# A change to a kernel

A Trainium2 kernel in raw Bass. Each change is traced through the code before it is run; then its result is given, and at the end why.

## The inputs

From the reference program:

~~~python
D_MODEL = 1024
BATCH = 1
SEQ = 256
DEPTH = 2
N_MIXERS = 2
N_A = (DEPTH + 1) // 2
N_B = DEPTH // 2
SSM_EXPAND = 2
D_INNER = SSM_EXPAND * D_MODEL
SSM_HEAD_DIM = 64
SSM_HEADS = D_INNER // SSM_HEAD_DIM
SSM_GROUPS = 8
SSM_HPG = SSM_HEADS // SSM_GROUPS
SSM_STATE = 128
CONV_K = 4
CONV_DIM = D_INNER + 2 * SSM_GROUPS * SSM_STATE
SSM_IN_DIM = D_INNER + CONV_DIM + SSM_HEADS
NORM_GROUP = D_INNER // SSM_GROUPS
CHUNK = 128
DT_MIN = 0.001
DT_MAX = 0.1
MLA_HEADS = 16
Q_LORA = 384
KV_LORA = 256
QK_NOPE = 64
QK_ROPE = 32
V_DIM = 64
QK_DIM = QK_NOPE + QK_ROPE
MLA_IN_DIM = Q_LORA + KV_LORA + QK_ROPE
ROPE_THETA = 10000.0
Q_BLOCK = 128
D_FF = 2816
EPS = 1e-6
N_A_LAYERS = DEPTH // 2
N_B_LAYERS = DEPTH - N_A_LAYERS
CONV_WIDTH = 3
N_HEADS = 8
HEAD_DIM = 64
ATT_WIDTH = N_HEADS * HEAD_DIM
RMS_EPS = 1e-6
_drawn_inputs = setup_inputs
def setup_inputs(seed=0):
    out = dict(first_inputs(seed))
    for name, value in second_inputs(seed + 1).items():
        if name != "x":
            out[name + "_2"] = value
    return out
def setup_inputs(seed=0):
    import zlib
    import numpy as np
    out = dict(_drawn_inputs(seed))
    spreads = {}
    factors = {'mla_q_a_norm': 7.234,
     'mla_kv_a_norm': 4.603,
     'mla_q_norm': 7.662,
     'mla_k_norm': 7.533,
     'norm_a_2': 3.686,
     'norm_kv_2': 8.0,
     'norm_b_2': 8.0,
     'norm_f_2': 2.858}
    for name, (base, spread) in spreads.items():
        noise = np.random.default_rng([zlib.crc32(name.encode()), seed]).standard_normal(out[name].shape)
        drawn = base * np.exp(spread * noise) if base else spread * noise
        out[name] = __import__('jax').numpy.asarray(drawn.astype(out[name].dtype))
    for name, factor in factors.items():
        out[name] = (out[name] * factor).astype(out[name].dtype)
    return out
~~~

## The kernel

This version passes the check below. Parts that the changes do not touch are left out, as marked.

~~~python
from contextlib import ExitStack
import numpy as np
import concourse.bass as bass
from concourse import mybir
P = 128
T = 256
TB = T // P
D = 1024
KD = D // P
FF = 2816
KF = FF // P
CW = 256
NC = FF // CW
UNIT = 2048
FIRST = UNIT // 2
RING = 4
DI = 2048
G, R, HP = 8, 4, 64
NH = G * R
# ... lines 20 to 22 left out
QK = NOPE + ROPE
# ... lines 24 to 27 left out
AW = 512
# ... lines 29 to 37 left out
PHASES = ["ffn0", "mamba", "ffn1", "ffn2", "mla", "ffn3", "conv", "stick"]
SSM_NORM, CQ_NORM, NORM_A, NORM_KV, NORM_B = (2 * P + n for n in (32, 48, 53, 61, 69))
def norm_col(i, j):
# ... lines 41 to 52 stand in the diff
    if name[:3] == "ffn":
        return (ffn_norm(int(name[3])),)
    return {"mla": (norm_col(1, 1),)}[name]
def weight_norm(u):
    def first(name):
# ... lines 58 to 65 left out
def unscaled(name):
    return name[:3] == "ffn" or name == "mla"
MAMBA_TURNS = {"dt": 1, "acs": 1, "btok": 1, "xs": 1, "cb": 1, "y": 1, "decay": 0, "state": 0, "g": TB}
SMALLS = 16 * 9
INV_FREQ = (np.float32(1.0) / np.float32(THETA) ** (np.arange(0, ROPE, 2, dtype=np.float32) / np.float32(ROPE)))
WHOLE = 1.5 * 2.0 ** 23
# ... lines 72 to 83 stand in the diff
    return 16 + 4 * s if s < 4 else 4 * (s - 4)
ROUNDS = 12
# ... lines 86 to 113 left out
    for name, first in (("y", 13), ("decay", 12), ("state", 13)):
# ... lines 115 to 118 left out
    last = range(n_u - deep, n_u)
    return [(n, 0) for n in last] + [(n, 1) for n in last]
class Place:
    def __init__(self):
        self.unit = self.split = self.turn = self.high = 0
        self.pair = 0
        self.gate = self.norm = self.sums = self.scaled = 0
        self.square = self.whole = self.pieces = 0
        self.name = self.next = None
    def layers(self):
        for self.name, self.next in zip(PHASES, PHASES[1:] + ["end"]):
            yield self.name
def program(nc, t, out):
# ... lines 132 to 137 stand in the diff
            return ctx.enter_context(nc.semaphore(name))
        def sb(name, shape, dt=F32):
            return ctx.enter_context(nc.sbuf_tensor(name, shape, dt))
        def overlaid(*specs):
            with ExitStack() as inner:
                return [inner.enter_context(nc.sbuf_tensor(*s)) for s in specs]
        decay_rows = nc.dram_tensor("decay_rows", (NH, T), F32).ap()
        raw = sb("raw", [P, RING, UNIT])
        w_hi = sb("w_hi", [P, RING, UNIT], F32R)
        w_lo = sb("w_lo", [P, RING, UNIT], F32R)
        x = sb("x", [P, TB, D])
        xT_hi, xT_lo = overlaid(("xT_hi", [P, KD, T], F32R), ("xT_lo", [P, KD, T], F32R))
        _, t1, _, t2 = overlaid(("_x1", [P, 5 * T], F32), ("t1", [P, 512], F32), ("_x2", [P, 6 * T], F32),
# ... lines 151 to 179 left out
        hT_hi, hT_lo = overlaid(("hT_hi", [P, KF, T], F32R), ("hT_lo", [P, KF, T], F32R))
        BT, CT, Btok, conv, E, xdt, xdtd, state, dtT = overlaid(
# ... lines 182 to 188 left out
        zr1, _, zn0, zr0, _, zn1 = overlaid(
# ... lines 190 to 196 left out
        (sz, _, ys, xsT, off, dtv, dta, dte, dt, ea, dA, nacs, eacs, dend, gss, gms, grs, sz0) = overlaid(
            ("sz", [P, TB, 512], F32), ("_junk", [P, D], F32), ("ys", [P, TB, DI], F32),
            ("xsT", [P, 4, T], F32), ("off", [P, GW], F32), ("dtv", [P, TB, NH], F32), ("dta", [P, TB, NH], F32),
            ("dte", [P, TB, NH], F32), ("dt", [P, TB, NH], F32), ("ea", [P, NH], F32),
            ("dA", [P, TB, NH], F32), ("nacs", [P, TB, NH], F32),
            ("eacs", [P, NH], F32), ("dend", [P, NH], F32), ("gss", [P, TB, G], F32),
# ... lines 203 to 210 left out
        (_, pm, _, pT) = overlaid(
            ("_kv", [P, TB, MH, NOPE + VD + 1], F32), ("pm", [P, 3, 512], F32),
            ("_q1", [P, MH, QK], F32), ("pT", [P, 2, 512], F32))
        (c_sb, g_sb, v_sb, y_sb, _, ct, ft) = overlaid(
            ("c_sb", [P, T], F32), ("g_sb", [P, T], F32), ("v_sb", [P, T], F32), ("y_sb", [P, T], F32),
            ("_xn2", [P, D + TB * D], F32), ("ct", [P, TB, 512], F32), ("ft", [P, 4, T], F32))
        (s_kT, _, s_v, s_qT, s_g, og) = overlaid(
# ... lines 218 to 224 stand in the diff
        sb("region_g", [P, 9024])
        def psum(name, n):
            return ctx.enter_context(nc.psum_tensor(name, [P, n, 512], F32))
        acc = psum("acc", 4)
        tr = psum("tr", 2)
        aux = psum("aux", 2)
# ... lines 231 to 233 left out
        raw_landed = [sem(f"raw_landed{i}") for i in range(RING)]
        hi_ready = sem("hi_ready")
# ... lines 236 to 241 stand in the diff
        tr_read = [sem(f"tr_read{i}") for i in range(2)]
        x_landed = [[sem(f"x_landed{b}{half}") for half in range(2)] for b in range(TB)]
        norms_landed = sem("norms_landed")
        rows_landed = sem("rows_landed")
        cols_ready = sem("cols_ready")
# ... lines 247 to 257 left out
        dve_chain = sem("dve_chain")
# ... lines 259 to 317 left out
        block = ctx.enter_context(nc.Block())
        def bank(p, b):
            return acc[:, 2 * (p % 2) + b, :]
# ... lines 321 to 324 left out
        def acc_free(inst, p, b, n=1):
            inst.then_inc(acc_read[2 * (p % 2) + b], n)
        def turn_done(eng, k, more=0):
            eng.wait_ge(tr_read[k % 2], k // 2 + 1 + more)
        def turn_free(inst, k):
            inst.then_inc(tr_read[k % 2], 1)
# ... lines 331 to 346 left out
        def heads(ap, n):
            return ap.rearrange("p (r l) -> p r l", r=n)
# ... lines 349 to 369 left out
        row_tiles = [(0, 48), (1, 128), (2, NORM_B + 8 - 2 * P), (3, 24)]
        @block.sync
        def _(sp):
# ... lines 373 to 376 left out
            def load(u, pieces, lap=None):
                if lap is not None:
                    sp.wait_ge(lo_ready, lap + (u - RING + 1))
                elif u >= RING:
                    sp.wait_ge(lo_ready, u - RING + 1)
                for dst, src in pieces:
                    sp.dma_start(dst, src).then_inc(raw_landed[u % RING], 16)
# ... lines 384 to 388 left out
            def down_unit(f, u, k0):
                dst = raw[:, u % RING, :].rearrange("p (k n) -> p k n", k=2)
                src = matrix(t["ffn_w_down"][f // 2, f % 2])[:, bass.ds(k0, 2), :]
                return [(dst[:, :, 0:512], src[:, :, 0:512]), (dst[:, :, 512:], src[:, :, 512:])]
            def load_gain():
                if c.next in ("mamba", "conv"):
                    row = t["norm_w"][0, 1] if c.next == "mamba" else t["norm_a_2"][0]
                    sp.dma_start(in_gain[:], across(row, D)).then_inc(gain_landed, 16)
            def ffn(f):
# ... lines 398 to 413 left out
                with sp.Fori(0 if u else 1, NC // 2) as i:
                    for j in range(4):
                        load(u + j, up_unit(f, u + j, j % 2, i * (2 * CW) + j // 2 * CW), 4 * i)
                u += 4 * (NC // 2)
                for j in range(2):
# ... lines 419 to 430 stand in the diff
                    src = matrix(w)[:, k:k + per, c0:c0 + width]
                    a = per // 2
                    load(c.unit, [(dst[:, 0:a], src[:, 0:a]), (dst[:, a:], src[:, a:])])
# ... lines 434 to 476 left out
        def _(pe):
            c = Place()
            def product(o, lh, ll, rh, rl, start, stop, skip=False):
                pe.matmul(o, lh, rh, start=start, stop=False, skip_group_check=skip)
                pe.matmul(o, lh, rl, start=False, stop=False, skip_group_check=skip)
                return pe.matmul(o, ll, rh, start=False, stop=stop, skip_group_check=skip)
            def claim(p, b, more=0):
                acc_done(pe, p - 2, b, more)
            def claim_turn(k, more=0):
                if k >= 2:
                    turn_done(pe, k - 2, more)
# ... lines 488 to 535 left out
            def token_unit(u, p, k0, nk, kt, width, lap=0, tbs=(0, 1), source=(xT_hi, xT_lo), at=0, done=True, mark=None,
# ... lines 537 to 542 left out
                for kk in range(nk):
                    for tb in tbs:
                        ts = slice(tb * P, (tb + 1) * P)
# ... lines 546 to 549 left out
                if done:
                    last.then_inc(unit_used, 1)
                elif mark:
                    last.then_inc(mark, 1)
            def feature_unit(u, p, k0, source=(xT_hi, xT_lo), s0=0):
                pe.wait_ge(lo_ready, u + 1)
# ... lines 556 to 563 left out
                last.then_inc(unit_used, 1)
            def feature_tile(u, p, k0, ft, done=False):
                pe.wait_ge(lo_ready, u + 1)
                for kk in range(4):
                    k = k0 + kk
                    w = slice(kk * 512 + ft * P, kk * 512 + ft * P + P)
                    last = product(bank(p, ft // 2)[:, ft % 2 * T:(ft % 2 + 1) * T], w_hi[:, u % RING, w], w_lo[:, u % RING, w],
# ... lines 571 to 582 stand in the diff
                        ready(n)
                    by_columns = c.next in SCALED and (n, tb) == (n_u - 1, 1)
                    steps = [(kk, nh) for kk in range(2) for nh in range(2)]
                    for kk, nh in sorted(steps, key=lambda s: s[1]) if by_columns else steps:
                        k = 2 * n + kk
                        if k == 0:
                            claim(p + tb, nh)
                        w = slice(kk * D + nh * 512, kk * D + nh * 512 + 512)
                        last = product(bank(p + tb, nh), source[0][:, k, ts], source[1][:, k, ts],
                                       w_hi[:, u % RING, w], w_lo[:, u % RING, w],
                                       k == 0, k == k_tiles - 1)
                        if by_columns and (kk, nh) == (1, 0):
                            last.then_inc(columns_done, 1)
                    if tb:
                        last.then_inc(unit_used, 1)
                    elif n == n_u - 1:
# ... lines 599 to 604 stand in the diff
                    part(n, 1)
                for n, tb in tail_parts(n_u, deep):
                    if (n, tb) == (n_u - 1, 1) and c.next != "end":
                        input_turns(c.next, 0)
# ... lines 609 to 620 left out
            def ffn(f):
# ... lines 622 to 648 left out
                def h_turn(k, lap=0):
                    for tb in range(TB):
                        acc_done(pe, p0 + (k - k0), tb, lap)
                    turn([(ft * T + tb * P, h[:, tb, ft * P:(ft + 1) * P])
                          for ft in range(2) for tb in range(TB)], k, lap)
                with pe.Fori(0, NC // 2) as i:
                    for j in range(2):
# ... lines 656 to 659 left out
                        h_turn(k0 + j, i)
                        token_unit(u + 1, p, 4, 4, KD, 512, lap=4 * i)
                c.unit, c.pair, c.turn = u0 + 2 * NC, p0 + NC, k0 + NC
                if f == 0:
# ... lines 664 to 671 stand in the diff
                def gate_part(quarter, tb):
                    half, second = quarter // 2, quarter % 2
                    token_unit(c.unit + half, c.pair, 2 * quarter, 2, KD, 512, tbs=(tb,), at=FIRST * second,
                               done=tb == 1 and second == 1)
                def dt_part(tb):
                    claim(c.pair + 1, tb)
                    if tb == 0:
                        pe.wait_ge(lo_ready, c.unit + 3)
                    slot, ts = (c.unit + 2) % RING, slice(tb * P, (tb + 1) * P)
# ... lines 681 to 684 left out
                    if tb:
                        last.then_inc(unit_used, 1)
# ... lines 687 to 695 left out
                def small(n, only=None):
                    for name, g in mamba_slots(n):
# ... lines 698 to 708 left out
                        elif name == "acs":
# ... lines 710 to 716 left out
                            end = tr[:, k % 2, (TB + 1) * P:(TB + 1) * P + NH]
# ... lines 718 to 734 left out
                        elif name == "cb":
# ... lines 736 to 740 left out
                            if g < G:
                                if g == 0:
                                    pe.wait_ge(conv_done, 4)
                                for tb in range(TB):
                                    ts = slice(tb * P, (tb + 1) * P)
# ... lines 746 to 798 left out
                def block(u, s, tb, k0, nk, first, last, width, source, at=0, stride=None):
                    pe.wait_ge(lo_ready, u + 1)
                    p, b = mla_bank(s)
                    if first:
                        claim(p0 + p, b)
                    stride = stride or width
                    ts = slice(tb * P, (tb + 1) * P)
                    for kk in range(nk):
                        w = slice(kk * stride + at, kk * stride + at + width)
                        inst = product(bank(p0 + p, b)[:, 0:width], source[0][:, k0 + kk, ts], source[1][:, k0 + kk, ts],
                                       w_hi[:, u % RING, w], w_lo[:, u % RING, w],
                                       first and kk == 0, last and kk == nk - 1)
                    return inst
# ... lines 812 to 1123 left out
        def _(act):
            c = Place()
            linked = [0]
            def link(inst):
                linked[0] += 1
                inst.then_inc(act_chain, 1)
# ... lines 1130 to 1136 stand in the diff
                else:
                    act.wait_ge(raw_landed[u % RING], lap * (32 // RING) + landed[u])
                    act.wait_ge(unit_used, lap + (u - RING + 1))
                norm = weight_norm(u)
# ... lines 1141 to 1146 left out
            def split_to(u):
                while c.split < min(u, n_units):
                    split(c.split)
                    c.split += 1
            def high(dst, at, k, scale, last):
                inst = act.activation(dst, tr[:, k % 2, at:at + P], ACT.Copy, scale=scale)
                if last:
                    inst.then_inc(turn_hi, 1)
            def split_first(u, part):
                if part:
                    act.wait_ge(raw_landed[u], 32)
# ... lines 1158 to 1160 left out
                for half in range(n):
                    at = slice(part * FIRST + half * FIRST // n, part * FIRST + (half + 1) * FIRST // n)
                    act.activation(w_hi[:, u, at], raw[:, u, at], ACT.Copy).then_inc(hi_ready if part else first_hi, 1)
# ... lines 1164 to 1212 left out
            def layer_input():
                for tb in range(TB):
# ... lines 1215 to 1221 left out
                    if tb and c.name in SCALED:
                        split_to(c.unit + 3)
# ... lines 1224 to 1231 stand in the diff
                u0, p0 = c.unit, c.pair
                layer_input() if u0 else opening()
                k0 = c.turn
                split_to(u0 + 4)
                act.wait_ge(rstd_ready, c.norm)
                def gate(n, lap=0):
                    act.wait_ge(unit_used, lap * 4 + (u0 + 2 * n + 2))
                    for tb in range(TB):
                        act.activation(sg[:, tb, :], bank(p0 + n, tb)[:, 0:CW], ACT.Silu,
                                       scale=rstd[:, tb:tb + 1]).then_inc(gated, 1)
                def hidden_high(n, at, lap=0):
                    k = k0 + n
# ... lines 1244 to 1264 stand in the diff
                act.wait_ge(unit_used, c.unit + 2)
                for tb in range(TB):
                    acc_free(act.activation(sz0[:, tb, :], bank(c.pair, tb), ACT.Silu), c.pair, tb)
                for tb in range(TB):
                    if tb:
                        act.wait_ge(unit_used, c.unit + 3)
# ... lines 1271 to 1289 left out
                def small(n):
                    slots = []
# ... lines 1292 to 1294 left out
                    for name, g, k in sorted(slots, key=lambda slot: slot[0] != "decay"):
                        if name == "acs":
# ... lines 1297 to 1299 left out
                            sums = tr[:, k % 2, 0:TB * NH].rearrange("p (b n) -> p b n", b=TB)
# ... lines 1301 to 1397 left out
                split_to(u + 5)
# ... lines 1399 to 1405 stand in the diff
                k0 = c.turn
                split_to(u0 + 4)
                act.wait_ge(rstd_ready, c.norm)
                def read_proj(tb, part):
                    p, b = mla_bank(2 * tb + part)
                    at, width = ((0, 512), (512, 160))[part]
                    if tb:
                        act.wait_ge(unit_used, u0 + 2 + part)
                    else:
                        act.wait_ge(mla_part, 1 + part)
                    acc_free(act.activation(proj[:, tb, at:at + width], bank(p0 + p, b)[:, 0:width], ACT.Copy,
                                            scale=rstd[:, tb:tb + 1]), p0 + p, b)
# ... lines 1418 to 1425 left out
                def latent_high(tb):
                    for j in range(5):
                        k = k0 + MLA_TURNS["p", tb, j // 4]
                        if j % 4 == 0:
                            act.wait_ge(turned, k + 1)
# ... lines 1431 to 1467 left out
                def read_turn(kind, tb, quad):
# ... lines 1469 to 1473 left out
                    else:
                        inst = act.activation(kT[0:QK, 4 * quad:4 * quad + 4, tb * P:(tb + 1) * P], src, ACT.Copy,
                                              scale=kcol[0:QK, :])
                    turn_free(inst, k)
                def exps(r):
                    tb, h0, nh = mla_round(r)
# ... lines 1480 to 1578 left out
            def short_conv():
                layer_input()
                for tb in range(TB):
                    if tb:
                        act.wait_ge(unit_used, c.unit + 2)
# ... lines 1584 to 1587 left out
                for f in range(KD + 1):
                    if f == 1:
                        k = c.turn
                        act.wait_ge(turned, k + 1)
# ... lines 1592 to 1596 left out
                    elif f:
                        p = c.pair + f - 1
                        act.wait_ge(unit_used, c.unit + 2 * f)
                        act.wait_ge(y_ready, f - 1)
                        act.activation(c_sb[:], bank(p, 0)[:, T:2 * T], ACT.Copy)
                        act.activation(g_sb[:], bank(p, 1)[:, T:2 * T], ACT.Silu).then_inc(gate_ready, 1)
                    split_to(c.unit + 2 * f + 4)
                    if f:
                        act.wait_ge(y_ready, f)
# ... lines 1606 to 1612 stand in the diff
                    split_to(c.unit + 4)
                    c.unit += 2
                    act.wait_ge(unit_used, c.unit)
# ... lines 1616 to 1643 left out
                act.wait_ge(unit_used, c.unit)
# ... lines 1645 to 1661 left out
                def out_high(j):
                    act.wait_ge(og_ready, j + 1)
                    act.activation(xT_hi[:, j, :], og[:, j % 2, :], ACT.Copy).then_inc(oT_hi_ready, 1)
                for hd in range(SH):
                    weights(hd)
# ... lines 1667 to 1673 stand in the diff
                act.wait_ge(rope_dve, 1)
                act.activation(sin[:], sin[:], ACT.Sin)
# ... lines 1676 to 1678 left out
                act.activation(strict_b[:], strict[:], ACT.Copy).then_inc(masks_ready, 1)
# ... lines 1680 to 1684 left out
            act.wait_ge(cols_ready, 1)
# ... lines 1686 to 1689 left out
        def _(dve):
            c = Place()
            linked = [0]
            def note(inst):
                linked[0] += 1
                inst.then_inc(dve_chain, 1)
                return linked[0]
            def link(inst):
# ... lines 1698 to 1706 stand in the diff
                    for a, b, n in norm:
# ... lines 1708 to 1713 stand in the diff
                    c.split += 1
            def split_half(u, half):
                at = slice(half * UNIT // 2, (half + 1) * UNIT // 2)
# ... lines 1717 to 1719 left out
                if half:
                    inst.then_inc(lo_ready, 1)
                    c.split = u + 1
            def low(dst, hi, at, k, scale, last):
# ... lines 1724 to 1727 left out
            def input_low(name, tb, halves=(0, 1)):
                for half in halves:
                    c.high += 1
                    dve.wait_ge(turn_hi, c.high)
# ... lines 1732 to 1763 left out
            def result(tb):
                dve.wait_ge(rstd_ready, 2 * c.norm + tb + 1)
# ... lines 1766 to 1773 left out
            def last_sums(scale):
                for n, (tb, nh) in enumerate(((0, 0), (0, 1), (1, 0), (1, 1))):
                    if tb:
                        dve.wait_ge(last_half, nh + 1)
                    else:
                        dve.wait_ge(half_done, c.sums)
                    xs = x[:, tb, 512 * nh:512 * (nh + 1)]
                    acc_free(dve.scalar_tensor_tensor(xs, bank(c.pair + tb, nh), scale, xs, ALU.mult, ALU.add),
# ... lines 1782 to 1794 stand in the diff
                             c.pair + tb, nh)
                if c.next == "end":
                    last_sums(scale)
                else:
                    dve.wait_ge(half_done, c.sums)
                    add(0, 0)
                    add(0, 1)
                    if c.next in SCALED:
                        scale_input(c.next, 0)
                        split_to(c.unit + 2)
                        input_low(c.next, 0, (0,))
                        c.pieces += 1
                        dve.wait_ge(columns_done, c.pieces)
                        add(1, 0)
                        dve.wait_ge(unit_used, c.unit)
                        add(1, 1)
                        input_low(c.next, 0, (1,))
                    else:
                        input_low(c.next, 0)
                        dve.wait_ge(unit_used, c.unit)
                        add(1, 0)
                        add(1, 1)
                c.pair += 2
            def ffn(f):
                u0, p0 = c.unit, c.pair
                layer_input() if u0 else opening()
                k0, h0, g0 = c.turn, c.high, c.gate
                split_to(u0 + 4)
                dve.wait_ge(rstd_ready, 2 * c.norm)
                def hidden(n, lap=0):
                    for tb in range(TB):
                        dve.wait_ge(gated, lap * 4 + (g0 + 2 * n + tb + 1))
# ... lines 1827 to 1829 left out
                def hidden_low(n, at, lap=0):
                    k = k0 + n
                    dve.wait_ge(turn_hi, lap * 2 + (h0 + n + 1))
# ... lines 1833 to 1856 stand in the diff
                c.pair += 2
                p0, u0 = c.pair, c.unit
                split_to(u0 + 3)
                def time_steps(k):
                    dve.wait_ge(turned, k + 1)
# ... lines 1862 to 1873 left out
                def small(n, conv_step=None):
                    for name, g in mamba_slots(n):
# ... lines 1876 to 1879 left out
                        elif name == "cb":
                            cb_turn[0] = k
                            dve.wait_ge(turned, k + 1)
# ... lines 1883 to 1981 left out
                split_to(u + 5)
# ... lines 1983 to 1989 stand in the diff
                k0 = c.turn
                split_to(u0 + 4)
                def latent_low(tb):
                    for j in range(5):
                        if j % 4 == 0:
                            c.high += 1
                            dve.wait_ge(turn_hi, c.high)
# ... lines 1997 to 2052 left out
                def tops(r):
                    tb, h0, nh = mla_round(r)
# ... lines 2055 to 2157 left out
            def short_conv():
                layer_input()
                split_to(c.unit + 4)
                for f in range(KD + 1):
                    if f:
                        p = c.pair + f - 1
                        if f == 1:
                            k = c.turn
                            dve.wait_ge(turned, k + 2)
# ... lines 2167 to 2188 left out
                    if f:
                        dve.wait_ge(yT_hi_ready, f)
                        dve.tensor_tensor(hT_lo[:, f - 1, :], y_sb[:], hT_hi[:, f - 1, :].bitcast(F32), ALU.subtract)\
# ... lines 2192 to 2198 stand in the diff
                    split_to(c.unit + 4)
                    c.unit += 2
                    dve.wait_ge(unit_used, c.unit)
# ... lines 2202 to 2211 left out
                def soft(two):
# ... lines 2213 to 2216 left out
                    dve.tensor_tensor(dst, dst, ln, ALU.add).then_inc(zl_ready, 1)
# ... lines 2218 to 2232 left out
                for j in range(SH // 2):
# ... lines 2234 to 2241 left out
                    inst = dve.tensor_tensor(xT_lo[:, j, :], og[:, j % 2, :], xT_hi[:, j, :].bitcast(F32), ALU.subtract)
                    if j < 2:
                        inst.then_inc(oT_lo_ready, 1)
# ... lines 2245 to 2251 stand in the diff
            def rotation():
                dve.wait_ge(small_landed, SMALLS)
# ... lines 2254 to 2267 left out
            def split_first(u, part):
# ... lines 2269 to 2276 left out
                inst.then_inc(lo_ready if part else first_lo, 1)
# ... lines 2278 to 2297 left out
        def _(pool):
            c = Place()
            linked = [0]
            def link(inst):
                linked[0] += 1
                inst.then_inc(pool_chain, 1)
                pool.wait_ge(pool_chain, linked[0])
# ... lines 2305 to 2459 left out
            def stick():
                norm(by_half=(0, 1))
                norm(by_half=(1,))
            run = {"mamba": mamba, "mla": mla, "conv": short_conv, "stick": stick}
            for name in c.layers():
                if name[:3] == "ffn":
# ... lines 2466 to 2472 stand in the diff
       "ssm_conv_b", "ssm_dt_bias", "ssm_a_log", "ssm_d", "ssm_norm_w", "ssm_w_out", "mla_w_in",
# ... lines 2474 to 2489 left out
~~~

## The check

Each version is built for the chip and then run in the instruction-level simulator with its race detector on. The run must end, and the outputs must be finite and agree with the reference within bounds. A version can fail by a data race, a semaphore race, a deadlock, NaN or inf, wrong values, a read of memory that it has not written, or a refusal by the build. The simulator fills memory that was never written with NaN and refuses most reads of bytes that still belong to an earlier tile.

## Change 1, to the kernel above

~~~diff
--- before.py
+++ after.py
@@ -41,12 +41,27 @@
     return 8 * (3 * i + j)
 def ffn_norm(f):
     return norm_col(f // 2, 2 * (f % 2))
-UNITS_OF = {"ffn": [UNIT] * (2 * NC + KF // 2),
+PAIRED = (2, 4, 6, 8)
+DOWN = KF // 2 + len(PAIRED)
+UNITS_OF = {"ffn": [UNIT] * (2 * NC + DOWN),
             "mamba": [UNIT] * 2 + [KD * NH] + [UNIT] * 22 + [UNIT] * 8,
             "mla": [UNIT] * 2 + [KD * 160] + [3 * 512] * 3 + [UNIT] * 2 + [UNIT] * 4,
             "conv": [UNIT] * 16 + [UNIT] * 4,
             "stick": [UNIT] * 4 + [UNIT] * 4 + [UNIT] * 2}
 SCALED = ("mamba", "conv", "stick")
+def down_order(following):
+    return [0, 1, 2, 3, 4, 5, 6, 8, 7, 9, 10] if following in SCALED else list(range(KF // 2))
+def down_unit_at(order, n):
+    at = order.index(n)
+    return at + sum(m in PAIRED for m in order[:at])
+def made_units():
+    made, u = [], 0
+    for name, following in zip(PHASES, PHASES[1:] + ["end"]):
+        if name[:3] == "ffn":
+            order = down_order(following)
+            made += [u + 2 * NC + down_unit_at(order, n) + 1 for n in order if n in PAIRED]
+        u += len(UNITS_OF[name.rstrip("0123")])
+    return made
 def unit_columns():
     return [n for name in PHASES for n in UNITS_OF[name.rstrip("0123")]]
 def input_norms(name):
@@ -72,12 +87,13 @@
 PI = float(np.float32(3.14159250))
 TWO_PI = (6.28125, 1.93500518798828125e-3, 3.0199159819e-7)
 def landed_counts():
-    counts, slots = [], [0] * RING
+    counts, slots, made = [], [0] * RING, made_units()
     for name in PHASES:
         n = UNITS_OF[name.rstrip("0123")]
         for k in range(len(n)):
             slot = len(counts) % RING
-            slots[slot] += 64 if name == "conv" and k < 2 * KD else 32
+            if len(counts) not in made:
+                slots[slot] += 64 if name == "conv" and k < 2 * KD else 32
             counts.append(slots[slot])
     return counts
 def conv_tile(s):
@@ -132,6 +148,7 @@
     cols_of_unit = unit_columns()
     n_units = len(cols_of_unit)
     landed = landed_counts()
+    made = made_units()
     ctx = ExitStack()
     with ctx:
         def sem(name):
@@ -218,7 +235,11 @@
             ("s_kT", [P, 4, T], F32), ("_xn", [P, D + TB * D], F32), ("s_v", [P, TB, AW], F32),
             ("s_qT", [P, 4, T], F32), ("s_g", [P, 4, T], F32), ("og", [P, 2, T], F32))
         (f_gain,) = overlaid(("f_gain", [P, D], F32))
-        _, in_gain = overlaid(("_g1", [P, 6 * D], F32), ("in_gain", [P, D], F32))
+        _, s_hi, s_lo = overlaid(("_s1", [P, 22 * P], F32), ("s_hi", [P, NC // 2, 4 * P], F32R),
+                                 ("s_lo", [P, NC // 2, 4 * P], F32R))
+        _, s_sum = overlaid(("_s2", [P, 22 * P + NC // 2 * 4 * P], F32), ("s_sum", [P, NC // 2, 4 * P], F32))
+        (part_sum,) = overlaid(("part_sum", [P, 4, 512], F32))
+        _, in_gain = overlaid(("_g1", [P, 8000], F32), ("in_gain", [P, D], F32))
         (_, rows, causal, strict) = overlaid(
             ("_junk2", [P, 2 * D], F32), ("rows", [P, 4, P], F32),
             ("causal", [P, P], F32), ("strict", [P, P], F32))
@@ -236,6 +257,11 @@
         lo_ready = sem("lo_ready")
         unit_used = sem("unit_used")
         half_done = sem("half_done")
+        t_made = sem("t_made")
+        s_made = sem("s_made")
+        s_hi_ready = sem("s_hi_ready")
+        s_lo_ready = sem("s_lo_ready")
+        parts_read = sem("parts_read")
         acc_read = [sem(f"acc_read{i}") for i in range(4)]
         turned = sem("turned")
         turn_hi = sem("turn_hi")
@@ -419,12 +445,11 @@
                     load(u + j, up_unit(f, u + j, j, (NC - 1) * CW))
                 u += 2
                 load_gain()
-                with sp.Fori(0, 2) as i:
-                    for j in range(4):
-                        load(u + j, down_unit(f, u + j, i * 8 + 2 * j), 4 * i)
-                for j in range(8, 11):
-                    load(u + j, down_unit(f, u + j, 2 * j))
-                c.unit = u + 11
+                order = down_order(c.next)
+                for n in order:
+                    at = u + down_unit_at(order, n)
+                    load(at, down_unit(f, at, 2 * n))
+                c.unit = u + DOWN
             def whole(w, k_tiles, per, c0, width):
                 for k in range(0, k_tiles, per):
                     dst = raw[:, c.unit % RING, 0:per * width].rearrange("p (k n) -> p k n", k=per)
@@ -571,12 +596,16 @@
                                    xT_hi[:, k, :], xT_lo[:, k, :], k == 0 and ft % 2 == 0, k == KD - 1, skip=True)
                 if done:
                     last.then_inc(unit_used, 1)
-            def sum_units(source, k_tiles, ready, middle=lambda: None):
+            def sum_units(source, k_tiles, ready, middle=lambda: None, order=None, paired=None):
                 u0, p, n_u = c.unit, c.pair, k_tiles // 2
+                order = order or list(range(n_u))
                 c.unit += n_u
+                if paired:
+                    c.unit += len(PAIRED)
                 c.pair += 2
-                def part(n, tb):
-                    u = u0 + n
+                def part(at, tb):
+                    n = order[at]
+                    u = u0 + (down_unit_at(order, n) if paired else n)
                     ts = slice(tb * P, (tb + 1) * P)
                     if tb == 0:
                         pe.wait_ge(lo_ready, u + 1)
@@ -599,6 +628,9 @@
                         last.then_inc(half_done, 1)
                 deep = 3 if c.next in SCALED else 2
                 for n in range(n_u - deep):
+                    if paired and order[n] in PAIRED:
+                        paired(order[n], u0 + down_unit_at(order, order[n]), p)
+                        continue
                     part(n, 0)
                     if n == 0:
                         middle()
@@ -664,8 +696,44 @@
                     pe.wait_ge(rows_landed, 16 * (len(row_parts) - 1))
                     for tile in row_tiles[1:]:
                         turn_rows(*tile)
+                c.turn += 2
+                def seven(n, u, p):
+                    first, last = n == PAIRED[0], n == PAIRED[-1]
+                    kq, kp = k0 + NC, k0 + NC + 1
+                    def rows(kk, tb):
+                        ts = slice(tb * P, (tb + 1) * P)
+                        return hT_hi[:, 2 * n + kk, ts], hT_lo[:, 2 * n + kk, ts]
+                    def row_sum(j):
+                        at = slice(j * P, (j + 1) * P)
+                        return s_hi[:, n // 2, at], s_lo[:, n // 2, at]
+                    def block(v, j):
+                        at = slice(j * 512, (j + 1) * 512)
+                        return w_hi[:, v % RING, at], w_lo[:, v % RING, at]
+                    pe.wait_ge(lo_ready, u + 1)
+                    turn_done(pe, k0 + n)
+                    pe.wait_ge(s_lo_ready, f * (NC // 2) + n // 2 + 1)
+                    if first and f == 0:
+                        pe.wait_ge(cols_ready, len(row_tiles))
+                    elif first:
+                        pe.wait_ge(parts_read, f)
+                    product(aux[:, 0, :], *rows(0, 0), *block(u, 0), first, last)
+                    product(bank(p, 0), *rows(1, 0), *block(u, 2), False, False)
+                    product(bank(p, 1), *row_sum(3), *block(u, 3), False, False).then_inc(unit_used, 1)
+                    pe.wait_ge(lo_ready, u + 2)
+                    product(aux[:, 1, :], *row_sum(2), *block(u + 1, 2), first, last)
+                    if first:
+                        claim_turn(kq)
+                    inst = product(tr[:, kq % 2, :], *row_sum(1), *block(u + 1, 0), first, last)
+                    if last:
+                        inst.then_inc(turned, 1)
+                    if first:
+                        claim_turn(kp)
+                    inst = product(tr[:, kp % 2, :], *row_sum(0), *block(u + 1, 1), first, last)
+                    if last:
+                        inst.then_inc(turned, 1)
+                    product(bank(p + 1, 0), *rows(1, 1), *block(u + 1, 3), False, False).then_inc(unit_used, 1)
                 sum_units((hT_hi, hT_lo), KF, lambda n: turn_done(pe, k0 + n),
-                          middle=lambda: h_turn(k0 + NC - 1))
+                          middle=lambda: h_turn(k0 + NC - 1), order=down_order(c.next), paired=seven)
             def mamba():
                 pe.wait_ge(consts, 9)
                 pe.wait_ge(masks_ready, 1)
@@ -1130,7 +1198,10 @@
                 act.wait_ge(act_chain, linked[0])
             def split(u, lap=None):
                 n = cols_of_unit[u]
-                if lap is None:
+                if u in made:
+                    act.wait_ge(t_made, made.index(u) + 1)
+                    act.wait_ge(unit_used, u - RING + 1)
+                elif lap is None:
                     act.wait_ge(raw_landed[u % RING], landed[u])
                     if u >= RING:
                         act.wait_ge(unit_used, u - RING + 1)
@@ -1224,8 +1295,8 @@
                 if unscaled(c.name):
                     squares_of_x(0)
                     squares_of_x(1)
-            def sums(k_tiles):
-                c.unit += k_tiles // 2
+            def sums(units):
+                c.unit += units
                 c.pair += 2
                 split_to(c.unit + (1 if c.next in SCALED else 2))
             def ffn(f):
@@ -1244,21 +1315,28 @@
                     act.wait_ge(turned, lap * 2 + (k + 1))
                     act.activation(hT_hi[:, bass.ds(at, 2), :].rearrange("p f t -> p (f t)"), tr[:, k % 2, :],
                                    ACT.Copy).then_inc(turn_hi, 1)
+                def row_sums_high(i):
+                    act.wait_ge(s_made, i + (f * (NC // 2) + 1))
+                    act.activation(s_hi[:, bass.ds(i, 1), :].rearrange("p f t -> p (f t)"),
+                                   s_sum[:, bass.ds(i, 1), :].rearrange("p f t -> p (f t)"), ACT.Copy)\
+                        .then_inc(s_hi_ready, 1)
                 with act.Fori(0, NC // 2) as i:
                     for j in range(2):
                         gate(j, i)
                         for v in range(2):
                             split(u0 + 4 + 2 * j + v, 4 * i)
                         hidden_high(j, i * 4 + 2 * j, i)
+                        if j == 0:
+                            row_sums_high(i)
                 c.split = u0 + 2 * NC + 2
                 gate(NC - 1)
-                split_to(u0 + 2 * NC + 4)
+                split_to(u0 + 2 * NC + 3)
                 hidden_high(NC - 1, 2 * (NC - 1))
-                c.unit, c.pair, c.turn = u0 + 2 * NC, p0 + NC, k0 + NC
+                c.unit, c.pair, c.turn = u0 + 2 * NC, p0 + NC, k0 + NC + 2
                 if f == 0:
                     rotation()
                     act.wait_ge(cols_ready, len(row_tiles))
-                sums(KF)
+                sums(DOWN)
             def mamba():
                 layer_input()
                 split_to(c.unit + 5)
@@ -1399,7 +1477,7 @@
                 small(23)
                 split_to(u + 7)
                 small(24)
-                sums(DI // P)
+                sums(DI // P // 2)
             def mla():
                 u0, p0 = c.unit, c.pair
                 layer_input()
@@ -1606,7 +1684,7 @@
                         act.activation(hT_hi[:, f - 1, :], y_sb[:], ACT.Copy).then_inc(yT_hi_ready, 1)
                 c.unit += 2 * KD
                 c.pair += KD
-                sums(KD)
+                sums(KD // 2)
             def stick():
                 layer_input()
                 for n in range(3):
@@ -1667,7 +1745,7 @@
                 for j in range(SH // 2):
                     out_high(j)
                 c.pair += SH // 4
-                sums(AW // P)
+                sums(AW // P // 2)
                 squares_of_x(0)
                 squares_by_half(1)
             def rotation():
@@ -1698,9 +1776,15 @@
                 dve.wait_ge(dve_chain, note(inst))
             def split(u, lap=0):
                 n = cols_of_unit[u]
+                if u + 1 in made:
+                    block_sums(u)
                 dve.wait_ge(hi_ready, u + 1 + lap)
                 norm = weight_norm(u)
-                if norm is None:
+                if u + 1 in made:
+                    for at in (slice(0, 512), slice(2 * 512, 4 * 512)):
+                        inst = dve.tensor_tensor(w_lo[:, u % RING, at], raw[:, u % RING, at],
+                                                 w_hi[:, u % RING, at].bitcast(F32), ALU.subtract)
+                elif norm is None:
                     inst = dve.tensor_tensor(w_lo[:, u % RING, 0:n], raw[:, u % RING, 0:n],
                                              w_hi[:, u % RING, 0:n].bitcast(F32), ALU.subtract)
                 else:
@@ -1708,6 +1792,13 @@
                         inst = dve.scalar_tensor_tensor(w_lo[:, u % RING, a:b], raw[:, u % RING, a:b], col(n),
                                                         w_hi[:, u % RING, a:b].bitcast(F32), ALU.mult, ALU.subtract)
                 inst.then_inc(lo_ready, 1)
+            def block_sums(u):
+                b = raw[:, u % RING, :].rearrange("p (b n) -> p b n", b=4)
+                s = raw[:, (u + 1) % RING, :].rearrange("p (b n) -> p b n", b=4)
+                dve.wait_ge(raw_landed[u % RING], landed[u])
+                link(dve.tensor_tensor(s[:, 0:2, :], b[:, 0:2, :], b[:, 1:4:2, :], ALU.add))
+                link(dve.tensor_tensor(s[:, 2, :], s[:, 0, :], b[:, 3, :], ALU.add))
+                dve.tensor_tensor(s[:, 3, :], s[:, 2, :], b[:, 2, :], ALU.add).then_inc(t_made, 1)
             def split_to(u):
                 while c.split < min(u, n_units):
                     split(c.split)
@@ -1782,13 +1873,16 @@
                              c.pair + tb, nh)
                     if n >= 2:
                         result(n - 2)
-            def sums(k_tiles, scale):
-                c.unit += k_tiles // 2
-                split_to(c.unit + (1 if c.next in SCALED else 2))
+            def sums(units, scale, parts=None):
+                c.unit += units
                 c.sums += 1
                 if c.sums == 1:
                     for landed_x in x_landed[0] + x_landed[1]:
                         dve.wait_ge(landed_x, 16)
+                if parts:
+                    split_to(c.unit)
+                    parts()
+                split_to(c.unit + (1 if c.next in SCALED else 2))
                 def add(tb, nh):
                     xs = x[:, tb, 512 * nh:512 * (nh + 1)]
                     acc_free(dve.scalar_tensor_tensor(xs, bank(c.pair + tb, nh), scale, xs, ALU.mult, ALU.add),
@@ -1833,24 +1927,60 @@
                     turn_free(dve.tensor_tensor(
                         hT_lo[:, bass.ds(at, 2), :].rearrange("p f t -> p (f t)"), tr[:, k % 2, :],
                         hT_hi[:, bass.ds(at, 2), :].rearrange("p f t -> p (f t)").bitcast(F32), ALU.subtract), k)
+                def row_sums(i):
+                    dve.wait_ge(turned, i * 2 + (k0 + 1))
+                    blocks = heads(tr[:, k0 % 2, :], 4)
+                    s = [s_sum[:, bass.ds(i, 1), at * P:(at + n) * P].rearrange("p a (b t) -> p (a b) t", b=n)
+                         for at, n in ((0, 2), (1, 1), (2, 1), (3, 1))]
+                    link(dve.tensor_tensor(s[0], blocks[:, 0:2, :], blocks[:, 1:4:2, :], ALU.subtract))
+                    link(dve.tensor_tensor(s[2], s[1], blocks[:, 0:1, :], ALU.subtract))
+                    dve.tensor_tensor(s[3], blocks[:, 2:3, :], s[2], ALU.add).then_inc(s_made, 1)
+                def row_sums_low(i):
+                    dve.wait_ge(s_hi_ready, i + (f * (NC // 2) + 1))
+                    low, full, high = (v[:, bass.ds(i, 1), :].rearrange("p f t -> p (f t)") for v in (s_lo, s_sum, s_hi))
+                    dve.tensor_tensor(low, full, high.bitcast(F32), ALU.subtract).then_inc(s_lo_ready, 1)
+                def add_parts():
+                    k = c.turn - 2
+                    p1, p6, q5, p7 = aux[:, 0, :], aux[:, 1, :], tr[:, k % 2, :], tr[:, (k + 1) % 2, :]
+                    def half(v, tb, nh):
+                        xs = x[:, tb, 512 * nh:512 * (nh + 1)]
+                        return dve.scalar_tensor_tensor(xs, v, 0.5, xs, ALU.mult, ALU.add)
+                    dve.wait_ge(turned, k + 2)
+                    v, w, d, e = (part_sum[:, n, :] for n in range(4))
+                    first = note(dve.tensor_tensor(v, p1, p6, ALU.add))
+                    half(p1, 0, 0).then_inc(parts_read, 1)
+                    dve.wait_ge(dve_chain, first)
+                    second = note(dve.tensor_tensor(w, p7, v, ALU.add))
+                    third = note(dve.tensor_tensor(d, q5, v, ALU.subtract))
+                    dve.wait_ge(dve_chain, second)
+                    turn_free(half(w, 1, 0), k + 1)
+                    fourth = note(dve.tensor_tensor(e, q5, w, ALU.subtract))
+                    dve.wait_ge(dve_chain, third)
+                    turn_free(half(d, 0, 1), k)
+                    dve.wait_ge(dve_chain, fourth)
+                    link(half(e, 1, 1))
                 with dve.Fori(0, NC // 2) as i:
                     for j in range(2):
                         hidden(j, i)
                         for v in range(2):
                             split(u0 + 4 + 2 * j + v, 4 * i)
+                        if j == 0:
+                            row_sums(i)
                         hidden_low(j, i * 4 + 2 * j, i)
+                        if j == 0:
+                            row_sums_low(i)
                 c.split = u0 + 2 * NC + 2
                 hidden(NC - 1)
-                split_to(u0 + 2 * NC + 4)
+                split_to(u0 + 2 * NC + 3)
                 hidden_low(NC - 1, 2 * (NC - 1))
-                c.unit, c.pair, c.turn = u0 + 2 * NC, p0 + NC, k0 + NC
+                c.unit, c.pair, c.turn = u0 + 2 * NC, p0 + NC, k0 + NC + 2
                 c.high, c.gate = h0 + NC, g0 + 2 * NC
                 if f == 0:
                     for tile in row_tiles[1:]:
                         copy_columns(*tile)
                     rotation()
                     dve.wait_ge(cols_ready, len(row_tiles))
-                sums(KF, 0.5)
+                sums(DOWN, 0.5, add_parts)
             def mamba():
                 layer_input()
                 c.unit += 3
@@ -1983,7 +2113,7 @@
                 small(23)
                 split_to(u + 7)
                 small(24)
-                sums(DI // P, 1.0)
+                sums(DI // P // 2, 1.0)
             def mla():
                 u0, p0 = c.unit, c.pair
                 layer_input()
@@ -2192,7 +2322,7 @@
                             .then_inc(yT_ready, 1)
                 c.unit += 2 * KD
                 c.pair += KD
-                sums(KD, 1.0)
+                sums(KD // 2, 1.0)
             def stick():
                 layer_input()
                 for n in range(3):
@@ -2245,7 +2375,7 @@
                     else:
                         acc_free(inst, pv, j % 2)
                 c.pair += SH // 4
-                sums(AW // P, 1.0)
+                sums(AW // P // 2, 1.0)
             def copy_columns(n, count):
                 dve.wait_ge(cols_turned, n + 1)
                 dve.tensor_copy(cols[:, n, 0:count], aux[:, n == 0, n % 4 * P:n % 4 * P + count]).then_inc(cols_ready, 1)
@@ -2466,7 +2596,7 @@
                     norm()
                     if name == "ffn0":
                         small_loads()
-                    c.turn += 4 + NC
+                    c.turn += 4 + NC + 2
                 else:
                     run[name]()
 INS = ["x", "positions", "norm_w", "ffn_w_gate", "ffn_w_up", "ffn_w_down", "ssm_w_in", "ssm_conv_w",
~~~

### Trace

Step 1. The hunks in order.
- Constants: `PAIRED`, `DOWN`, `down_order`, `down_unit_at` and `made_units`. A feed-forward layer grows from 33 to 37 ring units.
- `landed_counts`: a made unit adds nothing to its slot's DMA count.
- SBUF: `s_hi`, `s_lo`, `s_sum` and `part_sum` go in the region of 9024 columns, and `in_gain` moves to column 8000.
- Semaphores: `t_made`, `s_made`, `s_hi_ready`, `s_lo_ready`, `parts_read`.
- SP: down units load in `order`, and made units get no load.
- PE: `sum_units` takes an order and `paired`. `seven` writes `aux` 0 and 1, two `tr` turns and three `acc` banks.
- ACT: `split` waits on `t_made` for made units. `row_sums_high` is new inside the Fori. The `sums` argument becomes a unit count.
- DVE: `block_sums`, `row_sums`, `row_sums_low` and `add_parts` are new, the middle two inside the Fori.
- Pool: two more turns per feed-forward layer.

Step 2. Do the unit numbers agree? In natural order, `down_unit_at` gives 0, 1, 2, 4, 5, 7, 8, 10, 11, 13, 14 for n = 0 to 10, and the made units are 3, 6, 9, 12. With a SCALED follower, block 8 comes at 10 (made 11) and 7 at 12. Both end at 14, so `DOWN` = 15. The tail takes order positions 8 to 10 (7, 9, 10) or 9 to 10, with no paired member. `seven` increments `unit_used` twice. The counts close.

Step 3. Is a made slot free when DVE writes it? `block_sums(u)` writes raw slot (u+1)%4, last held by unit u-3. DVE made that unit's low part after `hi_ready`, so ACT had read it. SP reloads the slot for u+5 only after `lo_ready` reaches u+2. `block_sums` itself waits for `landed[u]`. `w_lo` block 1 of the source unit is not written, and `seven` reads only `block(u, 0)`, `(u, 2)` and `(u, 3)`. This closes.

Step 4. Is the algebra right? Name the hidden blocks Aij (i = tb, j = ft) and the weight blocks b0 to b3.
- Made blocks: b0+b1, b1+b3, b0+b1+b3, b0+b1+b2+b3.
- Row sums, with `tr` blocks in order A00, A10, A01, A11: A00-A10, A10-A11, A10-A11-A00, A01+A10-A11-A00.
- Tile (1,0) is p1+p6+p7 + A11·(b0+b1+b2+b3). The b0 terms leave A10, b1 and b3 cancel, and b2 leaves A11.
- Tile (0,1) is q5-p1-p6 + (A01+A10-A11-A00)·b3, which leaves A00·b1+A01·b3.
- Tile (1,1) is q5-w, which leaves A10·b1+A11·b3.
- Tile (0,0) is p1 + A01·b2.

All four are correct on paper.

Step 5. Space and overlays. `s_hi` has columns 2816 to 5376 and `s_lo` 5376 to 7936. `s_sum` starts at 2816+2560 = 5376, exactly on `s_lo`. `row_sums_low` therefore works in place, element on element, after ACT's read (`s_hi_ready`). `in_gain` ends at 9024, inside the region. `causal` and `strict` end at 2816. Whether some left-out user of columns 0 to 2048 meets `part_sum` cannot be read here.

Step 6. Operands of the new DVE instructions. `link(dve.tensor_tensor(s[0], blocks[:, 0:2, :], blocks[:, 1:4:2, :], ALU.subtract))` has both tensor inputs in `tr`, so both are PSUM. `dve.tensor_tensor(v, p1, p6, ALU.add)` has both in `aux`. The Trainium skill's PSUM page says a VectorE instruction may take at most one tensor input from PSUM, and that the second is read as zeros with no error. On the chip the row sums would thus be wrong. Whether the builder refuses this form is not shown, since the page speaks of a silent result. This is a fault, of class H if a builder check exists and F otherwise.

Step 7. Who else touches the `tr` bank while `row_sums` reads it? On ACT, `hidden_high(j, ...)` waits `act.wait_ge(turned, lap * 2 + (k + 1))`, then reads `tr[:, k % 2, :]` and increments `turn_hi`. On DVE, the old reader `hidden_low` waits for `turn_hi`, so it follows ACT. The new `row_sums(i)` waits only `dve.wait_ge(turned, i * 2 + (k0 + 1))`. At i = 0 both waits are met by the same increment, `turned` = k0+1, and both engines read bank k0%2 over all 128 partitions. Could another wait hold one back? `split(u0 + 5)` on DVE waits for `hi_ready`, which ACT raises before `hidden_high` starts, so it puts `row_sums` after ACT's split and not after ACT's turn read. `s_made` orders only `row_sums_high`, which comes after ACT's read. Nothing separates the two reads. The PSUM page counts a ScalarE read with a VectorE read on one bank and quadrant as a collision. This stands as an unordered PSUM bank conflict from the first trip.

Step 8. The chain inside the hardware loop. `link` is `dve.wait_ge(dve_chain, note(inst))`, and `note` raises `linked[0]` once at trace time. `row_sums` sits in `dve.Fori(0, NC // 2)` and is traced once, while it runs five times. Let L be the count before the loop.
- Trip 0: the first link waits for L+1 and the second for L+2; both are exact.
- Trip 1: the semaphore already holds L+2. The first instruction writes `s_sum[:, 1, 0:256]`, the wait for L+1 passes at once, and `link(dve.tensor_tensor(s[2], s[1], ...))` reads block 1 of it. The next wait, for L+2, passes too, and the third instruction reads `s[2]`.
- Trips 2 to 4 are the same. At the end the semaphore can hold L+10 while `linked[0]` is L+2.

Does queue order cover this read after write? The VectorE page says the DRAIN does not make a same-engine read after write safe, and names the semaphore as the remedy. No instruction stands between writer and reader. No printed line adds the missing 8 back to `linked[0]`.

Step 9. What follows the loop? Every later link waits on a number 8 too low: `block_sums` reads `s[:, 0, :]` right after writing it, and in `add_parts` the wait for `first` before reading `v` passes early. Each feed-forward layer adds 8 more. Waits are too easy rather than impossible, so no deadlock comes from this.

Step 10. Remaining counters. `s_made`, `s_hi_ready` and `s_lo_ready` use the offset f·5 + i + 1, matching five increments per layer. PE waits for f·5 + n//2 + 1 with n//2 = 1 to 4, within five. `parts_read` reaches f before layer f reuses `aux`. `claim_turn(kq)` and `claim_turn(kp)` wait for turns k0+9 and k0+10, which `hidden_low` frees. `add_parts` waits for `turned` k+2, and the last `seven` increments twice. `split_to(c.unit)` before `add_parts` needs `unit_used` only up to units PE can finish without that addition, since the tail's banks are already claimed. No hang shows.

Step 11. Weighing. The run should reach ffn0's loop. There the ACT and DVE reads of one `tr` bank are unordered on trip 0, and the `s_sum` read after write is unordered from trip 1 on every schedule. Both are data races that the detector should report before any output is compared. The main rival is a build refusal over two PSUM inputs, with wrong values from the same instruction behind it. The forecast is a data race in `row_sums`.

Verdict before the run: it fails with a data race (chance of passing: 9 in 100).

### Result

The version was refused by the build.

~~~text
AssertionError: tensor_tensor: in0 and in1 cannot both be in PSUM; an instruction reads at most one non-scalar input from PSUM (copy one to SBUF first)
  line 1767, in program: @block.vector
  line 2426, in _: ffn(int(name[3])) if name[:3] == "ffn" else run[name]()
  line 1968, in ffn: row_sums(i)
  line 1935, in row_sums: link(dve.tensor_tensor(s[0], blocks[:, 0:2, :], blocks[:, 1:4:2, :], ALU.subtract))
~~~

## Trying a fix

Step 6 found it: lines 1935 and 1968 of the message are the `tr` pair in `row_sums`, and `p1` with `p6` repeats it. One operand of each goes through SBUF. Steps 7 and 8 are mended too, by `turn_hi` and a semaphore counted per trip.

~~~diff
--- before.py
+++ after.py
@@ -263,4 +263,5 @@
         s_lo_ready = sem("s_lo_ready")
         parts_read = sem("parts_read")
+        s_chain = sem("s_chain")
         acc_read = [sem(f"acc_read{i}") for i in range(4)]
         turned = sem("turned")
@@ -1929,10 +1930,14 @@
                         hT_hi[:, bass.ds(at, 2), :].rearrange("p f t -> p (f t)").bitcast(F32), ALU.subtract), k)
                 def row_sums(i):
-                    dve.wait_ge(turned, i * 2 + (k0 + 1))
+                    def chained(inst, n):
+                        inst.then_inc(s_chain, 1)
+                        dve.wait_ge(s_chain, i * 3 + (f * (NC // 2) * 3 + n))
+                    dve.wait_ge(turn_hi, i * 2 + (h0 + 1))
                     blocks = heads(tr[:, k0 % 2, :], 4)
                     s = [s_sum[:, bass.ds(i, 1), at * P:(at + n) * P].rearrange("p a (b t) -> p (a b) t", b=n)
                          for at, n in ((0, 2), (1, 1), (2, 1), (3, 1))]
-                    link(dve.tensor_tensor(s[0], blocks[:, 0:2, :], blocks[:, 1:4:2, :], ALU.subtract))
-                    link(dve.tensor_tensor(s[2], s[1], blocks[:, 0:1, :], ALU.subtract))
+                    chained(dve.tensor_copy(s[0], blocks[:, 1:4:2, :]), 1)
+                    chained(dve.tensor_tensor(s[0], blocks[:, 0:2, :], s[0], ALU.subtract), 2)
+                    chained(dve.tensor_tensor(s[2], s[1], blocks[:, 0:1, :], ALU.subtract), 3)
                     dve.tensor_tensor(s[3], blocks[:, 2:3, :], s[2], ALU.add).then_inc(s_made, 1)
                 def row_sums_low(i):
@@ -1948,5 +1953,6 @@
                     dve.wait_ge(turned, k + 2)
                     v, w, d, e = (part_sum[:, n, :] for n in range(4))
-                    first = note(dve.tensor_tensor(v, p1, p6, ALU.add))
+                    link(dve.tensor_copy(v, p1))
+                    first = note(dve.tensor_tensor(v, p6, v, ALU.add))
                     half(p1, 0, 0).then_inc(parts_read, 1)
                     dve.wait_ge(dve_chain, first)
~~~

Each sum now has one PSUM input. `s_chain` rises by three per trip and fifteen per layer, as its waits count, while `dve_chain` keeps its trace-time count outside the loop. Waiting for `turn_hi` adds no cycle, since `hidden_low` already waits for the same value. The copies reuse their destinations, so no SBUF is added. The remaining risks are the extra semaphore, unseen users of `part_sum`'s columns, and a fault in the ring that the refusal hid. Chance of passing: 66 in 100.

The patched version failed with a data race.

~~~text
RaceCondition: Single-core race (core 0)
WRITE(raw) without proper synchronization with prior op READ(raw) which is DVE instruction #130, but this WRITE is only synchronized with DVE instructions through #129.
Prior Instruction I-8417 : DVE TensorTensor wait:S[hi_ready]>=28 out=[dt.float32r@w_lo_set+6144:[[8192, 128], [1, 512]]] in=[dt.float32@raw_set+6144:[[8192, 128], [1, 512]], dt.float32@w_hi_set+6144:[[8192, 128], [1, 512]]] op=AluOpType.subtract 
Current Instruction I-8424 : DVE TensorTensor wait:S[raw_landed2]>=256 out=[dt.float32@raw_set+6144:[[8192, 128], [1, 1024]]] in=[dt.float32@raw_set+4096:[[8192, 128], [1, 1024]], dt.float32@raw_set+4608:[[8192, 128], [1024, 2], [1, 512]]] op=AluOpType.add  update:S[dve_chain]++1
~~~

### A second try, on top of the first

The build refusal is gone; a race that it hid now shows. Instruction I-8417, with `hi_ready` at 28, is the first subtraction of unit 27's `split`: 27 is a made unit's source in ffn0, and it reads `raw` slot 3. I-8424 waits for `raw_landed2`, so it opens `block_sums(30)` and writes made unit 31 into that slot. SP loads unit 30 once `lo_ready` reaches 27, which covers units up to 26 only, so the landing wait does not cover unit 27's reads. Step 3 took DVE's queue order for enough. The first `link` line in `block_sums` sets it off. A repair has to wait until unit u-3's low part is complete. `lo_ready` at u-2 says exactly that. One line in `block_sums` serves every made unit.

~~~diff
--- before.py
+++ after.py
@@ -1798,4 +1798,5 @@
                 s = raw[:, (u + 1) % RING, :].rearrange("p (b n) -> p b n", b=4)
                 dve.wait_ge(raw_landed[u % RING], landed[u])
+                dve.wait_ge(lo_ready, u - 2)
                 link(dve.tensor_tensor(s[:, 0:2, :], b[:, 0:2, :], b[:, 1:4:2, :], ALU.add))
                 link(dve.tensor_tensor(s[:, 2, :], s[:, 0, :], b[:, 3, :], ALU.add))
~~~

Unit u-3 raises `lo_ready` to u-2 on its last subtraction, after both reads of the slot, so the write is ordered behind them. DVE issued that increment earlier, so the wait cannot deadlock, and later increments follow the counted ones. ffn0's loop already ran without a report. The remaining risks lie past it: `add_parts`, the reuse of `aux` and `s_sum` in later layers, overlays in left-out lines, and the error bounds of the new sums. Chance of passing: 66 in 100.

The patched version passed the check.

The run confirms that the wait on `lo_ready` removes the last race reported and that the repaired sums stay within the bounds; the patched version was not run on a chip. The patches cure the refusal and the race, and keep the change. They give up an early start of `row_sums`, which now follows ScalarE's read, make `block_sums` wait for the low part of unit u-3, and add a copy to `row_sums` and one to `add_parts`. No run tested the `turn_hi` wait or `s_chain` alone.

## Why change 1 failed

The deciding rule is the one-PSUM-input limit on VectorE, which the Trainium skill's PSUM page gives and the builder asserts while it traces the kernel. Before the change, the printed DVE instructions on `tr`, such as the one in `hidden_low`, paired one PSUM input with one in SBUF.

The second rule is the race detector's: between two VectorE instructions it does not take issue order as ordering a write behind an earlier read. No run shows that a chip would let this write overtake the read. In the printed lines before the change DVE only read `raw`, and SP's wait on `lo_ready` put each reload behind those reads; `block_sums` made DVE a writer there.

On a chip. The build refuses this version, so no program exists and nothing reaches a chip.

The trace in hindsight. Step 6 quoted the refused line and the rule, then left the class open between H and F. Step 11 made the wrong choice: it ranked races "that the detector should report before any output is compared" without putting the build first. An illegal operand pair that the builder refuses is met before any simulated access, and the check's own order, built and then run, shows that.

The bank conflict of step 7 and the race of step 8 were never reached in the version traced, though the printed lines support both. Step 11 went too far in calling the two reads of step 7 a data race: neither read changes data, the PSUM page describes a bank collision, and nothing printed shows that the detector reports one. The patched version has neither: `dve.wait_ge(turn_hi, i * 2 + (h0 + 1))` orders the two readers of `tr`, and `s_chain` is waited for with values that grow with `i`. The counts too low of step 9 go with them, since `linked[0]` no longer advances in the loop.

Step 3 closed the raw slot partly on VectorE having "made that unit's low part", which is issue order. The second run refuted that: no wait before the first write in `block_sums(30)` covered the completion of the read, so "This closes" was wrong. The wait on `lo_ready` supplies what the step took for granted.

To carry over. When a change adds VectorE instructions with two tensor inputs on matmul or transpose results, resolve both inputs through their aliases to `tr`, `aux` or `acc`. Two PSUM tensor inputs are refused by this build, and such a refusal ranks ahead of any race. When a change makes an engine write a buffer that it only read before, look for a wait that covers the completion of its own earlier reads.
